# A change to a kernel

A Trainium2 kernel in raw Bass. Each change is traced through the code before it is run; then its result is given, and at the end why.

## The inputs

From the reference program:

~~~python
D_MODEL = 1024
BATCH = 1
SEQ = 256
DEPTH = 1
D_MIX = D_MODEL
CONV_W = D_MIX // 4
LRU_W = (D_MIX - CONV_W) // 2
GLA_V = D_MIX - CONV_W - LRU_W
CONV_K = 31
LRU_CONV_K = 4
LRU_BLOCKS = 6
LRU_BW = LRU_W // LRU_BLOCKS
LRU_C = 8.0
GLA_HEADS = 4
GLA_DV = GLA_V // GLA_HEADS
GLA_DK = GLA_DV // 2
GLA_RANK = 16
GLA_TAU = 16.0
GLA_CHUNK = 64
IN_WIDTH = 2 * CONV_W + 2 * LRU_W + 2 * GLA_HEADS * GLA_DK + GLA_V + GLA_RANK + GLA_V
N_GROUPS = 4
EXPERTS_PER_GROUP = 4
TOP_K = 2
D_EXPERT = D_MODEL // 2
EPS = 1e-6
GRID_W = 64
CTX_LEN = 256
RET_HEADS = 4
RET_QK_DIM = 128
RET_V_DIM = 256
RET_QK_WIDTH = RET_HEADS * RET_QK_DIM
RET_V_WIDTH = RET_HEADS * RET_V_DIM
RET_CHUNK = 128
ROPE_BASE = 10000.0
HY_WIDTH = 512
HY_SHORT = 3
HY_POS_DIM = 33
HY_BANDS = (HY_POS_DIM - 1) // 2
HY_FFN = 64
HY_DECAY_TARGET = 1e-2
HY_FAST_PCT = 0.3
HY_SLOW_PCT = 1.5
EXPERTS_PER_GROUP_2 = 8
N_EXPERTS = N_GROUPS * EXPERTS_PER_GROUP_2
EXPERT_HIDDEN = 512
MOE_BLOCK = 128
def setup_inputs(seed=0):
    out = dict(first_inputs(seed))
    for name, value in second_inputs(seed + 1).items():
        if name != "x":
            out[name + "_2"] = value
    return out
def setup_inputs(seed=0):
    import zlib
    import numpy as np
    out = dict(_drawn_inputs(seed))
    spreads = {}
    factors = {'g_mix': 6.458,
     'conv_dw_b': 6.959,
     'conv_ln_g': 8.0,
     'conv_ln_b': 8.0,
     'lru_conv_b': 6.719,
     'lru_b_a': 8.0,
     'lru_b_i': 8.0,
     'gla_b_gate': 8.0,
     'gla_norm_g': 8.0,
     'g_ffn': 4.647,
     'b_route_group': 8.0,
     'b_route_expert': 7.612,
     'g_final': 2.701,
     'norm1_g_2': 3.479,
     'norm2_g_2': 3.423,
     'b_in_2': 6.27,
     'hy_conv_b_2': 8.0,
     'hy_ffn_b1_2': 8.0,
     'hy_ffn_freq_2': 8.0,
     'hy_ffn_b2_2': 8.0,
     'router_group_b_2': 8.0,
     'router_expert_b_2': 8.0}
    for name, (base, spread) in spreads.items():
        noise = np.random.default_rng([zlib.crc32(name.encode()), seed]).standard_normal(out[name].shape)
        drawn = base * np.exp(spread * noise) if base else spread * noise
        out[name] = jnp.asarray(drawn.astype(out[name].dtype))
    for name, factor in factors.items():
        out[name] = (out[name] * factor).astype(out[name].dtype)
    return out
~~~

## The kernel

This version passes the check below. Parts that the changes do not touch are left out, as marked.

~~~python
from contextlib import ExitStack
import concourse.bass as bass
import numpy as np
from concourse import mybir
F32 = mybir.dt.float32
ALU = mybir.AluOpType
ACT = mybir.ActivationFunctionType
AX = mybir.AxisListType
P = 128
T = 256
TT = T // P
D = 1024
DK = D // P
# ... lines 14 to 16 left out
GH, GDK, GDV, GCH = 4, 48, 96, 64
# ... lines 18 to 22 left out
SLOTS = 6
SLAB = 4096
BANKS = 8
CAP = 64
WIN_CUTS = [(0, 512), (512, 896), (896, 1280), (1280, 1664), (1664, 2064), (2064, 2448)]
WOUT_CUTS = [(0, 384), (384, 768), (768, 1024)]
WIN2_ORDER = [512, 1024, 1536, 0, 2048, 2560, 3072, 3584, 4096, 4608, 5120, 5632, 6144]
COLS = [("c", 8), ("c2", 16), ("b_ada", 48), ("b_ada2", 48), ("g_mix", 8), ("conv_w", 62), ("conv_b", 2), ("ln_g", 2),
# ... lines 31 to 37 stand in the diff
    n_ += w_
NCOL = n_
def stream_plan():
    ada1 = [("ada1", j) for j in range(12)]
    ada2 = [("ada2", j) for j in range(12)]
    first = (ada1[0:4] + [("win", j) for j in range(6)] + ada1[4:12] + ada2[0:4] + [("wout", j) for j in range(3)]
             + ada2[4:12])
    second = ([("win2", j) for j in range(13)] + [("ret_o", 0), ("ret_o", 1), ("hy_o", 0), ("wout2", 0), ("wout2", 1)])
    return first, second
def bank_plan():
    names = ["n1_ss", "f1", "a1_0", "f2", "f3_00", "f3_01", "f3_10", "f3_11", "a1_1", "f4_0", "f4_1",
             "f5_0", "f5_1", "f5_2", "f5_3",
             "cvg", "cvv", "lrx01", "lrx2", "lry01", "lry2", "q01", "k01", "v0", "v1", "glr", "lgp", "og01", "og23",
# ... lines 51 to 57 left out
              "st0", "st1", "st2", "st3", "rk01", "rk23", "q2_01", "q2_23", "rq01", "rq23",
              "g01", "g23", "g45", "g67", "s0", "s1", "s2", "s3", "o0", "o1", "rs0", "o2", "rs1", "o3", "rs2", "rs3"]
    names += [f"hy{2 * j}" for j in range(6)] + [f"gr{2 * j}" for j in range(4)] + [f"gh{2 * j}" for j in range(4)]
# ... lines 61 to 66 stand in the diff
    for n in names:
        b = int(n[-1]) if n.startswith("moe") else at % BANKS
        at += not n.startswith("moe")
# ... lines 70 to 72 left out
def build(nc, a, out):
    first, second = stream_plan()
    place = bank_plan()
    N1 = len(first)
# ... lines 77 to 79 left out
    slab_no = {key: n for n, key in enumerate(first)}
    slab_no.update({key: N2 + n for n, key in enumerate(second)})
    with ExitStack() as ctx:
        def sb(name, shape):
            return ctx.enter_context(nc.sbuf_tensor(name, shape, F32))
        sems = {}
        def S(name):
            if name not in sems:
                sems[name] = ctx.enter_context(nc.semaphore(name.replace(" ", "_")))
            return sems[name]
# ... lines 90 to 92 left out
        landed = [S(f"landed{s}") for s in range(SLOTS)]
        freed = [S(f"freed{s}") for s in range(SLOTS)]
        ring = sb("ring", [P, SLOTS, SLAB])
        cols = sb("cols_sb", [P, NCOL])
        X = sb("X", [P, DK, T])
        H = sb("H", [P, DK, T])
        W = sb("W", [P, DK, T])
        HF = sb("HF", [P, 2, 2, HYW])
        marks = sb("marks", [P, 2 * P + CAP])
        ident = marks[:, 0:P]
        before = marks[:, P:2 * P]
        places = marks[:, 2 * P:2 * P + CAP]
        ones = sb("ones", [P, P])
        wr = sb("wr", [P, DK * 20 + DK * 36])
        root = sb("root", [P, T])
        rstd = sb("rstd", [P, T])
# ... lines 109 to 128 stand in the diff
            if len(shape) == 1:
                return v
            names = "abcd"[:len(shape)]
            return v.rearrange(f"p ({' '.join(names)}) -> p {' '.join(names)}",
                               **{k: s for k, s in zip(names[1:], shape[1:])})
        def col(name, i=0, n=1, rows=slice(0, P)):
            return cols[rows, AT[name] + i:AT[name] + i + n]
# ... lines 136 to 144 left out
        qT = view(24, 2, T, rows=PAIR)
        kT1 = view(26, 2, T, rows=PAIR)
        vtok = view(28, TT, GH * GDV)
        glr = view(31, T, rows=16)
        lgx = view(32, 2, T, rows=PAIR)
        bcum = view(34, 2, T, rows=PAIR)
        diff = view(36, 2, T, rows=PAIR)
        eb = view(38, 2, T, rows=PAIR)
        lruw = view(40, 2, LT, P)
        gmask = view(43, P)
        segm = view(43.5, T, rows=PAIR)
        glaw = view(44.5, 2, PAIR, rows=16)
        qz = view(46, GH, T, rows=PAIR)
        kin = view(50, 2, T, rows=PAIR)
# ... lines 159 to 165 stand in the diff
        deltas = view(14, HYW)
        basis = view(16, 2, TT, T)
        fw3 = view(20, 1024, rows=64)
        arg = view(24, T, rows=64)
        rnd = view(25, T, rows=64)
        hid1 = view(26, T, rows=64)
        hid2 = view(27, T, rows=64)
# ... lines 173 to 179 left out
        put = view(22, T)
# ... lines 181 to 196 left out
        brow = view(24, 1536, rows=1)
# ... lines 198 to 220 left out
        gla_root = view(56, GH, T, rows=GDV)
# ... lines 222 to 224 left out
        rv = {"gexp": route[:, 80:88].rearrange("p (t g) -> p t g", t=TT), "pexp": route[:, 256:258]}
# ... lines 226 to 229 left out
        def bank(name):
            return psum[place[name][0]]
        def wait_product(eng, name):
            b, use = place[name]
            eng.wait_ge(filled[b], use + 1)
        def gone(name):
            return drained[place[name][0]]
        def wait_taken(eng, name):
            b, use = place[name]
            eng.wait_ge(drained[b], use + 1)
        def wait_slab(eng, n):
            eng.wait_ge(landed[n % SLOTS], 32 * (n // SLOTS + 1))
        def used_up(eng, i, j, n0):
            n = n0 + 2 + j
            eng.wait_ge(freed[n % SLOTS], i + n // SLOTS + 1)
        def up_slab(e):
            return 3 * e - 2 if e else -1
        def slab(key, k, w, base=0):
            s = slab_no[key] % SLOTS
            return ring[:, s, base:base + k * w].rearrange("p (k w) -> p k w", k=k)
# ... lines 250 to 252 left out
        def experts(sp, m, w_gate, w_up, w_down, n0, count):
            by_expert = [w.rearrange("e (k p) f -> e p k f", p=P) for w in (w_gate, w_up, w_down)]
            def one(n, kind, which, turns=None):
                w = by_expert[kind]
                k = w.shape[2]
                s = n % SLOTS
                src = w[which].rearrange("o p k f -> p (o k) f")
                dst = ring[:, s, :].rearrange("p (k w) -> p k w", k=k)
                if turns is None:
                    sp.wait_ge(freed[s], n // SLOTS)
                else:
                    sp.wait_ge(freed[s], turns + n // SLOTS)
# ... lines 265 to 285 left out
        def _(sp):
            def load(n, halves):
                s = n % SLOTS
                if n >= SLOTS:
                    sp.wait_ge(freed[s], n // SLOTS)
                for dst, src in halves:
                    sp.dma_start(dst, src).then_inc(landed[s], 16)
            def columns(n, w, c0, c1):
                v = w.rearrange("(k p) f -> p k f", p=P)[:, :, c0:c1]
                d = ring[:, n % SLOTS, 0:8 * (c1 - c0)].rearrange("p (k w) -> p k w", k=8)
                load(n, [(d[:, 0:4], v[:, 0:4]), (d[:, 4:8], v[:, 4:8])])
            for key in first + second:
                n = slab_no[key]
# ... lines 299 to 307 left out
                elif kind == "wout":
# ... lines 309 to 311 left out
                    low = a["w_out"][640:1024, c0:c1].rearrange("(k p) f -> p k f", p=GDV)
                    load(n, [(ring[:, n % SLOTS, 0:5 * w].rearrange("p (k w) -> p k w", k=5), top),
                             (ring[0:GDV, n % SLOTS, 5 * w:9 * w].rearrange("p (k w) -> p k w", k=4), low)])
# ... lines 315 to 320 left out
                elif kind == "hy_o":
                    v = a["hy_w_o_2"].rearrange("(k p) f -> p k f", p=P)
                    d = ring[:, n % SLOTS, :].rearrange("p (k w) -> p k w", k=4)
                    load(n, [(d[:, 0:2], v[:, 0:2]), (d[:, 2:4], v[:, 2:4])])
            experts(sp, 2, a["expert_w1_2"], a["expert_w3_2"], a["expert_w2_2"], N3, E2)
# ... lines 326 to 331 stand in the diff
                wait_taken(pool_e, f"f5_{n}")
            pool_e.memset(k2z[:, :, :, :, :], 0.0).then_inc(S("heads zero"), 1)
            wait_taken(pool_e, "m1_ss")
            pool_e.memset(hypad[:, :, 0:1], 0.0)
            pool_e.memset(hypad[:, :, T + 1:T + 2], 0.0).then_inc(S("hyena pads zero"), 1)
        def readout_act(act, h):
# ... lines 338 to 343 left out
            nc.scalar.activation(root[:, :], bank(f"rs{h}")[:, 0:T], ACT.Sqrt, scale=1.0 / RDV,
                                 bias=col("eps")).then_inc(gone(f"rs{h}"), 1)
        @block.scalar
        def _(act):
            steps = [0]
            def link(ins):
# ... lines 350 to 355 stand in the diff
                                         ACT.Square).then_inc(S("squared"), 1)
            def norm_root(key):
                wait_product(act, key + "_ss")
                nc.scalar.activation(root[:, :], bank(key + "_ss")[:, 0:T], ACT.Sqrt, scale=1.0 / D,
                                     bias=col("eps")).then_inc(gone(key + "_ss"), 1)
            def modulate(key, dst, scales, shifts, ready):
                act.wait_ge(S("norm scaled"), NORM[key] + 1)
                for k in range(DK):
                    if shifts is None:
                        ins = nc.scalar.activation(dst[:, k, :], dst[:, k, :], ACT.Copy, scale=scales(k))
# ... lines 366 to 370 left out
            act.dma_start(X[:, :, :], a["xT"]).then_inc(S("x loaded"), 16)
            act.dma_start(view(12, 12 * T), a["fpack"]).then_inc(S("filter pack loaded"), 16)
            act.dma_start(marks[:, :], a["marks"]).then_inc(S("mixer pack loaded"), 16)
# ... lines 374 to 380 stand in the diff
            nc.scalar.activation(sml[:, 6:9], sml[:, 3:6], ACT.Ln).then_inc(S("softplus log"), 1)
            act.wait_ge(S("x loaded"), 16)
            squares("n1", X)
            norm_root("n1")
            act.wait_ge(S("filter pack loaded"), 16)
# ... lines 386 to 391 stand in the diff
            for n in range(4):
# ... lines 393 to 398 stand in the diff
                nc.scalar.activation(HF[:, n // 2, n % 2, :], bank(f"f5_{n}")[:, :], ACT.Copy,
                                     scale=1.0 / T).then_inc(gone(f"f5_{n}"), 1)
            wait_product(act, "cvg")
            nc.scalar.activation(cvsg, bank("cvg")[:, :].rearrange("p (a b) -> p a b", a=2),
                                 ACT.Sigmoid).then_inc(gone("cvg"), 1)
            for n, (t0, m) in {"lrx01": (0, 2), "lrx2": (2, 1)}.items():
                wait_product(act, n)
                nc.scalar.activation(lxpad[:, t0:t0 + m, LRU_K - 1:],
                                     bank(n)[:, 0:m * T].rearrange("p (a b) -> p a b", a=m),
                                     ACT.Copy).then_inc(gone(n), 1)
            for n, (t0, m) in {"lry01": (0, 2), "lry2": (2, 1)}.items():
                wait_product(act, n)
                nc.scalar.activation(gy[:, t0:t0 + m, :], bank(n)[:, 0:m * T].rearrange("p (a b) -> p a b", a=m),
                                     ACT.Gelu_apprx_tanh).then_inc(gone(n), 1)
            for n, dst in (("q01", qT), ("k01", kT1)):
                wait_product(act, n)
                nc.scalar.activation(dst, bank(n)[0:PAIR, :].rearrange("p (a b) -> p a b", a=2),
                                     ACT.Copy).then_inc(gone(n), 1)
            for tt in range(TT):
                wait_product(act, f"v{tt}")
                nc.scalar.activation(vtok[:, tt, :], bank(f"v{tt}")[:, 0:GH * GDV],
                                     ACT.Copy).then_inc(gone(f"v{tt}"), 1)
            wait_product(act, "glr")
            nc.scalar.activation(glr, bank("glr")[0:16, 0:T], ACT.Copy).then_inc(gone("glr"), 1)
            wait_product(act, "lgp")
            for pr in range(2):
                ins = nc.scalar.activation(lgx[:, pr, :], bank("lgp")[0:PAIR, pr * T:pr * T + T], ACT.Identity,
                                           bias=col("gla_b", pr, rows=slice(0, PAIR)))
            ins.then_inc(gone("lgp"), 1)
            wait_taken(act, "lgp")
            lnb = W[0:PAIR, 0:2, :]
# ... lines 430 to 435 stand in the diff
                nc.scalar.activation(ig[:, t, :], bank(f"lru{t}")[:, T:2 * T], ACT.Sigmoid,
                                     bias=col("lru_bi", t)).then_inc(gone(f"lru{t}"), 1)
            wait_taken(act, "lru2")
            act.wait_ge(S("softplus ready"), 1)
            for t in range(LT):
# ... lines 441 to 446 stand in the diff
            nc.scalar.activation(diff, diff, ACT.Exp, scale=1.0 / 16.0)
            nc.scalar.activation(gdec[:, :, :], bcum.rearrange("p a (c s) -> p a c s", s=GCH)[:, :, :, GCH - 1],
                                 ACT.Exp, scale=1.0 / 16.0).then_inc(S("gate powers ready"), 1)
            act.wait_ge(S("lru root arg"), 1)
            nc.scalar.activation(xc, xc, ACT.Sqrt, scale=2.0).then_inc(S("lru root ready"), 1)
            for n, h in (("og01", 0), ("og23", 2)):
                wait_product(act, n)
                nc.scalar.activation(sog[0:GDV, h:h + 2, :], bank(n)[0:GDV, :].rearrange("p (a b) -> p a b", a=2),
                                     ACT.Silu).then_inc(gone(n), 1)
            for n, h in (("o01", 0), ("o23", 2)):
                wait_product(act, n)
                nc.scalar.activation(W[0:GDV, 4 + h:6 + h, :], bank(n)[0:GDV, :].rearrange("p (a b) -> p a b", a=2),
                                     ACT.Square).then_inc(S("gla squared"), 1)
            for n, h in (("os01", 0), ("os23", 2)):
# ... lines 461 to 466 stand in the diff
            nc.scalar.activation(root[:, :], bank("var")[:, 0:T], ACT.Sqrt, scale=1.0 / CONV_W,
                                 bias=col("eps")).then_inc(gone("var"), 1)
            act.wait_ge(S("conv scaled"), 1)
            for t in range(CT):
                nc.scalar.activation(u2[:, t, :], u2[:, t, :], ACT.Silu, scale=col("ln_g", t),
                                     bias=col("ln_b", t)).then_inc(S("mix u ready"), 1)
            for n in X1:
                wait_taken(act, n)
            act.dma_start(HC, a["ctxT"]).then_inc(S("ctx loaded"), 16)
            act.dma_start(view(61, 1920), a["lpack"]).then_inc(S("late pack loaded"), 16)
# ... lines 477 to 486 stand in the diff
                nc.scalar.activation(rv["gexp"], rv["gexp"], ACT.Exp).then_inc(S("route group exp"), 1)
                act.wait_ge(S("route pair arg"), m + 1)
                nc.scalar.activation(rv["pexp"], rv["pexp"], ACT.Exp).then_inc(S("route pair exp"), 1)
            def by_token_copies(m):
                for n in range(4):
                    name = f"ht{m}_{n}"
                    wait_product(act, name)
                    nc.scalar.activation(htok[:, n // 2, 512 * (n % 2):512 * (n % 2) + 512], bank(name)[:, :],
                                         ACT.Copy).then_inc(gone(name), 1)
            def experts_act(m, n0, count):
                def gathered(i, e):
                    act.wait_ge(S(f"moe{m} gathered"), i * 2 + e + 1)
                    nc.scalar.activation(hexp[:, e % 2, :, :], psum[4][:, :].rearrange("p (a b) -> p a b", a=DK),
                                         ACT.Copy).then_inc(S(f"moe{m} tokens ready"), 1)
                def silu(i, e):
                    used_up(act, i, up_slab(e), n0)
                    nc.scalar.activation(sact[CAP:P, :], psum[5][0:CAP, :],
                                         ACT.Silu).then_inc(S(f"moe{m} silu ready"), 1)
                def turn(i, last=False):
                    for e in (0, 1):
# ... lines 507 to 509 left out
                        nc.scalar.activation(yexp[CAP * e:CAP * e + CAP, 0:512], psum[6][0:CAP, :],
                                             ACT.Copy).then_inc(S(f"moe{m} left half ready"), 1)
# ... lines 512 to 521 left out
                with act.If(crowded > 0):
                    with act.Fori(0, count) as e:
                        for f in range(4):
                            act.wait_ge(S(f"over{m} product"), e * 4 + f + 1)
# ... lines 526 to 531 stand in the diff
            squares("nf", X)
            norm_root("nf")
            modulate("nf", X, lambda k: col("g_final", k), None, "x3 ready")
            act.wait_ge(S("x3 ready"), 8)
# ... lines 536 to 538 left out
            def two(n, h, dst, func, bias=None, scale=1.0):
# ... lines 540 to 543 left out
                ins.then_inc(gone(n), 1)
# ... lines 545 to 550 left out
            for tt in range(TT):
                wait_product(act, f"kc{tt}")
                nc.scalar.activation(KC[:, tt, :], bank(f"kc{tt}")[:, :], ACT.Copy).then_inc(gone(f"kc{tt}"), 1)
            for half in range(2):
                for what, dst in (("vx", V), ("vc", VC)):
                    for tt in range(TT):
                        n = f"{what}{half}{tt}"
                        wait_product(act, n)
                        nc.scalar.activation(dst[:, tt, 512 * half:512 * half + 512], bank(n)[:, :],
                                             ACT.Copy).then_inc(gone(n), 1)
            act.wait_ge(S("log decay ready"), 1)
            for tt in range(TT):
                nc.scalar.activation(ctxdec[:, 0, :, tt], lgs[:, 3, 0:4], ACT.Exp, scale=col("rpos", tt))
                nc.scalar.activation(ctxdec[:, 1, :, tt], lgs[:, 3, 4:8], ACT.Exp,
                                     scale=col("pos", tt)).then_inc(S("ctx decay ready"), 1)
            for h in range(RH):
                wait_product(act, f"st{h}")
                nc.scalar.activation(S0[:, h, :, :], bank(f"st{h}")[:, :].rearrange("p (a b) -> p a b", a=2),
                                     ACT.Copy).then_inc(gone(f"st{h}"), 1)
            two("q2_01", 0, qraw, ACT.Identity, 0)
            two("q2_23", 2, qraw, ACT.Identity, 2)
            for j in range(4):
                two(f"g{2 * j}{2 * j + 1}", 2 * j, sg, ACT.Silu, 16 + 2 * j)
# ... lines 574 to 583 left out
            act.wait_ge(S("hyena pads zero"), 1)
            for j in range(6):
# ... lines 586 to 589 left out
                ins.then_inc(gone(f"hy{2 * j}"), 1)
# ... lines 591 to 595 left out
            for tt in range(TT):
                wait_product(act, f"zt{tt}")
                nc.scalar.activation(ztok[:, tt, :], bank(f"zt{tt}")[:, :], ACT.Copy).then_inc(gone(f"zt{tt}"), 1)
# ... lines 599 to 616 left out
        def _(dve):
# ... lines 618 to 622 left out
            def take(ins, name):
                ins.then_inc(gone(name), 1)
# ... lines 625 to 657 left out
            def ada1(p):
                wait_product(dve, f"a1_{p}")
                take(V_.tensor_tensor(mod1[:, 8 * p:8 * p + 8], bank(f"a1_{p}")[:, 0:8], col("b_ada", 8 * p, 8),
                                      ALU.add), f"a1_{p}")
            def ada2(p):
                wait_product(dve, f"a2_{p}")
# ... lines 664 to 676 left out
            for n in range(4):
# ... lines 678 to 680 left out
                V_.tensor_tensor(filt[:, n // 2, n % 2, :], bank(name)[:, :], decay[:, n // 2, :],
                                 ALU.mult).then_inc(gone(name), 1)
# ... lines 683 to 698 left out
            dve.wait_ge(S("pads zero"), 1)
# ... lines 700 to 740 left out
            dve.wait_ge(S("heads zero"), 1)
# ... lines 742 to 745 left out
            for h in range(GH):
                ins = V_.scalar_tensor_tensor(qz[:, h, :], qT[:, h // 2, :], col("head", h % 2, rows=slice(0, PAIR)),
# ... lines 748 to 763 left out
            ins.then_inc(gone("k2t"), 1)
            for n, h in (("sc01", 0), ("sc23", 2)):
                wait_product(dve, n)
                V_.tensor_tensor(sm[:, h:h + 2, :, :].rearrange("p a b c -> p (a b) c"),
                                 bank(n)[:, :].rearrange("p (a b) -> p a b", a=4),
                                 bc(gmask.unsqueeze(1), [P, 4, P]), ALU.mult).then_inc(gone(n), 1)
            for c in range(3):
                wait_product(dve, f"kv{c}")
                kv = bank(f"kv{c}")[0:PAIR, 0:4 * GDV].rearrange("p (a b) -> p a b", a=2)
# ... lines 773 to 780 left out
            for n, o, h in (("os01", "o01", 0), ("os23", "o23", 2)):
                wait_taken(dve, n)
                link(V_.reciprocal(gla_root[:, h:h + 2, :], gla_root[:, h:h + 2, :]))
                tmp = W[0:GDV, 4 + h:6 + h, :]
                take(V_.tensor_tensor(tmp, bank(o)[0:GDV, :].rearrange("p (a b) -> p a b", a=2),
                                      gla_root[:, h:h + 2, :], ALU.mult), o)
            wait_taken(dve, "og23")
            for h in range(GH):
                V_.scalar_tensor_tensor(sog[0:GDV, h, :], W[0:GDV, 4 + h, :], col("gla_g", h, rows=slice(0, GDV)),
                                        sog[0:GDV, h, :], ALU.mult, ALU.mult).then_inc(S("mix o ready"), 1)
# ... lines 791 to 798 left out
            ins.then_inc(gone("mu"), 1)
# ... lines 800 to 805 left out
            def add_to_x(names, gate, width=2):
                for j, n in enumerate(names):
# ... lines 808 to 812 left out
                    ins.then_inc(gone(n), 1)
# ... lines 814 to 818 left out
            def R(lo, n):
                return route[:, lo:lo + n]
            def R2(lo, m):
                return route[:, lo:lo + TT * m].rearrange("p (t m) -> p t m", t=TT)
            def routing(m, n, bias, tie):
                w = 4 + 4 * n
                L = R2(0, w)
                wait_product(dve, f"rt{m + 1}")
# ... lines 827 to 833 stand in the diff
                    link(V_.tensor_reduce(best, dst, AX.X, ALU.max))
                    link(V_.tensor_tensor(dst, dst, bc(best.unsqueeze(2), [P, TT, k]), ALU.is_equal))
                link(V_.tensor_reduce(gmax, L[:, :, 0:4], AX.X, ALU.max))
                V_.tensor_tensor(gexp, L[:, :, 0:4], bc(gmax.unsqueeze(2), [P, TT, 4]),
                                 ALU.subtract).then_inc(S("route group arg"), 1)
                one_hot(first, L[:, :, 0:4], gmax, "tie4", 4)
                es, m1, oh1, e2, m2, oh2 = R2(176, n), R(192, 2), R2(200, n), R2(216, n), R(232, 2), R2(240, n)
                for t in range(TT):
                    prod = route[:, 112:112 + 4 * n].rearrange("p (e g) -> p e g", g=4)
                    link(V_.tensor_tensor(prod, L[:, t, 4:].rearrange("p (g e) -> p e g", g=4),
                                          bc(first[:, t, :].unsqueeze(1), [P, n, 4]), ALU.mult))
# ... lines 845 to 847 left out
                link(V_.scalar_tensor_tensor(e2, oh1, -3.0e38, es, ALU.mult, ALU.add))
                link(V_.tensor_reduce(m2, e2, AX.X, ALU.max))
                one_hot(oh2, e2, m2, f"tie{n}", n)
# ... lines 851 to 857 stand in the diff
                                           bc(first[:, t, :].unsqueeze(2), [P, 4, n]),
                                           bc(both[:, t, :].unsqueeze(1), [P, 4, n]), ALU.mult)
                ins.then_inc(S("chosen"), 1)
                link(V_.tensor_reduce(gsum, gexp, AX.X, ALU.add))
                dve.wait_ge(S("route pair exp"), m + 1)
                w1, w2 = R(258, 2), R(260, 2)
# ... lines 864 to 870 left out
                for t in range(TT):
                    link(V_.tensor_tensor(comb[:, t, 0:4 * n].rearrange("p (g e) -> p g e", g=4),
                                          bc(first[:, t, :].unsqueeze(2), [P, 4, n]),
# ... lines 874 to 887 left out
            def experts_dve(m, n0, count):
# ... lines 889 to 897 left out
                def turn(i, last=False):
                    for e in (0, 1):
# ... lines 900 to 917 left out
                        if e:
                            dve.wait_ge(S(f"moe{m} turned"), i + 1)
                            V_.tensor_copy(put, psum[7][:, T:2 * T]).then_inc(S(f"moe{m} put ready"), 1)
# ... lines 921 to 941 left out
                for b in range(4, BANKS):
                    wait_product(dve, f"moe{m}_{b}")
# ... lines 944 to 992 left out
                    V_.tensor_scalar(Dm[:, jt, :], irow, col("pos1", jt), lgs[:, 4, 4 + h:5 + h],
                                     ALU.subtract, ALU.mult)
                    ins = V_.tensor_scalar(dtmp[:, jt, :], irow, col("pos1", jt), lgs[:, 3, h:h + 1],
                                           ALU.subtract, ALU.mult)
# ... lines 997 to 1020 left out
            for kt in range(2):
# ... lines 1022 to 1024 left out
                V_.tensor_tensor(Y[:, 1, kt, :], bank(zr)[:, :], HF[:, 1, kt, :], ALU.mult).then_inc(gone(zr), 1)
# ... lines 1026 to 1042 left out
            for j in range(4):
                n = f"ro{2 * j}"
                wait_product(dve, n)
                V_.tensor_tensor(H[:, 2 * j:2 * j + 2, :], bank(n)[:, :].rearrange("p (a b) -> p a b", a=2),
                                 sigR[:, 2 * j:2 * j + 2, :], ALU.mult).then_inc(gone(n), 1)
# ... lines 1048 to 1056 left out
            routing(1, 8, "br2", "tie8")
# ... lines 1058 to 1062 left out
        def _(pe):
            order = list(place)
            done = [0]
            def begin(name):
                while order[done[0]] != name:
                    assert order[done[0]].startswith("a"), (order[done[0]], name)
                    done[0] += 1
                done[0] += 1
                b, use = place[name]
                if use:
                    pe.wait_ge(drained[b], use)
                return psum[b]
            def end(ins, name):
                ins.then_inc(filled[place[name][0]], 1)
            def mm(out_, lhsT, rhs, start, stop):
                return nc.tensor.matmul(out_, lhsT, rhs, start=start, stop=stop)
            def ss(name, src_tiles, signal, base, per):
                b = begin(name)
                n = len(src_tiles)
                for k, t in enumerate(src_tiles):
                    if k % per == 0:
                        pe.wait_ge(S(signal), base + k // per + 1)
                    rows = t.shape[0]
                    ins = mm(b[0:rows, 0:T], ones[0:rows, 0:rows], t, k == 0, k == n - 1)
                end(ins, name)
# ... lines 1088 to 1105 stand in the diff
                        ins.then_inc(freed[slab_no[key] % SLOTS], 1)
            def free_and_end(ins, key, name):
                end(ins, name)
                pe.wait_ge(filled[place[name][0]], place[name][1] + 1)
                pe.sem_inc(freed[slab_no[key] % SLOTS], 1)
            def proj(name, w, c0, src, tiles, m=P, free=None, nk=DK):
                b = begin(name)
                for t in range(tiles):
                    for k in range(nk):
                        ins = mm(b[0:m, t * T:t * T + T], w[:, k, c0 + t * m:c0 + t * m + m], src[:, k, :],
# ... lines 1116 to 1118 left out
                else:
                    end(ins, name)
            def by_token(name, w, c0, width, src, tt, free=None, bias=None):
                b = begin(name)
                for k in range(DK):
                    ins = mm(b[:, 0:width], src[:, k, tt * P:tt * P + P], w[:, k, c0:c0 + width], k == 0,
                             k == DK - 1 and bias is None)
                if bias is not None:
                    ins = mm(b[:, 0:width], ones[0:1, :], bias, False, True)
                if free:
                    free_and_end(ins, free, name)
                else:
                    end(ins, name)
            pe.wait_ge(S("ones set"), 1)
            norm("n1")
# ... lines 1134 to 1140 stand in the diff
            end(mm(b[0:64, 0:T], fw2, hid1, True, True), "f2")
            pe.wait_ge(S("sine ready"), 2)
            for tt in range(TT):
                for half in range(2):
                    b = begin(f"f3_{tt}{half}")
                    end(mm(b[:, :], hid2[:, tt * P:tt * P + P], fw3[:, half * HYW:half * HYW + HYW], True, True),
                        f"f3_{tt}{half}")
            ada(1, 1)
            pe.wait_ge(S("filter abs"), 4)
            for half in range(2):
                b = begin(f"f4_{half}")
                for tt in range(TT):
                    ins = mm(b[:, :], ones[:, :], absf[:, tt, half, :], tt == 0, tt == TT - 1)
                end(ins, f"f4_{half}")
            pe.wait_ge(S("filter pair ready"), 1)
            for n in range(4):
                ri, kt = n // 2, n % 2
                b = begin(f"f5_{n}")
                for tt in range(TT):
                    ins = mm(b[:, :], basis[:, ri, tt, kt * P:kt * P + P], absf[:, tt, ri, :], tt == 0, tt == TT - 1)
                end(ins, f"f5_{n}")
            pe.wait_ge(S("h1 ready"), DK)
            keys = [("win", j) for j in range(6)]
            ws = [slab(k, 8, c1 - c0) for k, (c0, c1) in zip(keys, WIN_CUTS)]
            def arrived(key):
                wait_slab(pe, slab_no[key])
# ... lines 1167 to 1177 left out
            proj("k01", ws[3], GH * GDK, H, 2, m=PAIR, free=keys[3])
            arrived(keys[4])
            for tt in range(TT):
                by_token(f"v{tt}", ws[4], 0, GH * GDV, H, tt)
            proj("glr", ws[4], GH * GDV, H, 1, m=16, free=keys[4])
            pe.wait_ge(S("mixer pack loaded"), 48)
            wait_taken(pe, "glr")
            b = begin("lgp")
            for pr in range(2):
                ins = mm(b[0:PAIR, pr * T:pr * T + T], glaw[:, pr, :], glr, True, True)
            end(ins, "lgp")
            arrived(keys[5])
            proj("og01", ws[5], 0, H, 2, m=GDV)
            proj("og23", ws[5], 2 * GDV, H, 2, m=GDV, free=keys[5])
            ada(1, 2)
            pe.wait_ge(S("lru conv ready"), 1)
            for t in range(LT):
                b = begin(f"lru{t}")
                for g in range(2):
                    ins = mm(b[:, g * T:g * T + T], lruw[:, g, t, :], xc[:, t, :], True, True)
                end(ins, f"lru{t}")
            ada(1, 3)
            pe.wait_ge(S("gla keys ready"), 1)
            b = begin("k2t")
# ... lines 1202 to 1206 left out
            end(ins, "k2t")
            pe.wait_ge(S("gla queries ready"), 1)
            for h in range(GH):
                if h % 2 == 0:
                    b = begin(f"sc{h}{h + 1}")
                for tt in range(TT):
                    o = (2 * (h % 2) + tt) * P
                    s = slice(tt * P, tt * P + P)
                    ins = mm(b[:, o:o + P], kin[:, h // 2, s], qz[:, h, s], True, True)
                if h % 2:
                    end(ins, f"sc{h - 1}{h}")
            wait_taken(pe, "k2t")
            wait_taken(pe, "v1")
            for c in range(3):
                b = begin(f"kv{c}")
                for pr in range(2):
                    ins = mm(b[0:PAIR, pr * 192:pr * 192 + 192], k2z[:, c // 2, c % 2, pr, :],
                             vtok[:, c // 2, pr * 192:pr * 192 + 192], True, True)
                end(ins, f"kv{c}")
# ... lines 1226 to 1256 left out
            pe.wait_ge(S("mix o ready"), GH)
            mix = ([u2[:, t, :] for t in range(CT)] + [gy[:, t, :] for t in range(LT)]
                   + [sog[0:GDV, h, :] for h in range(GH)])
            for k in range(8):
# ... lines 1261 to 1268 left out
                for n, src in enumerate(mix):
                    rows = src.shape[0]
# ... lines 1271 to 1273 left out
                if k in (2, 7):
                    if k == 7:
                        free_and_end(ins, key, "wo67")
                    else:
                        ins.then_inc(freed[slab_no[key] % SLOTS], 1)
# ... lines 1279 to 1312 left out
            def experts_pe(m, n0, count):
# ... lines 1314 to 1318 left out
                def weights(i, j, k):
                    n = n0 + 2 + j
                    pe.wait_ge(landed[n % SLOTS], i * 32 + 32 * (n // SLOTS + 1))
# ... lines 1322 to 1329 left out
                def gate_up(i, e):
                    pe.wait_ge(S(f"moe{m} tokens ready"), i * 2 + e + 1)
                    ws = [weights(i, up_slab(e) - 1 + half, DK) for half in range(2)]
                    for k in range(DK):
                        for half in range(2):
                            ins = mm(psum[5][CAP * half:CAP * half + CAP, :], hexp[:, e % 2, k, :], ws[half][:, k, :],
                                     k == 0, k == DK - 1)
                            if k == DK - 1:
                                ins.then_inc(freed[(n0 + 1 + up_slab(e) + half) % SLOTS], 1)
# ... lines 1339 to 1344 left out
                def down(i, e, j):
# ... lines 1346 to 1353 left out
                    ins.then_inc(freed[(n0 + 2 + j) % SLOTS], 1)
                def turn(i, last=False):
# ... lines 1356 to 1369 left out
                    pe.wait_ge(S(f"moe{m} put ready"), i + 1)
# ... lines 1371 to 1524 left out
            for c in range(HYT):
                if c % 2 == 0:
                    b = begin(f"yt{c}")
                for n in range(4):
                    ri, kt = n // 2, n % 2
                    ins = mm(b[:, (c % 2) * T:(c % 2) * T + T], Y[:, ri, kt, c * P:c * P + P], mcs[:, ri, kt, :],
                             n == 0, n == 3)
                if c % 2:
                    end(ins, f"yt{c - 1}")
            pe.wait_ge(S("readout ready"), RH)
            for j in range(2):
                key = ("ret_o", j)
                w = slab(key, 8, 512)
# ... lines 1538 to 1542 left out
            w = slab(key, 4, 1024)
# ... lines 1544 to 1547 left out
            for j in range(2):
                key = ("wout2", j)
                w = slab(key, 8, 512)
# ... lines 1551 to 1561 left out
def packs(i):
# ... lines 1563 to 1565 left out
    def padded(v, rows=P):
        v = np.asarray(v)
        out = np.zeros((rows,) + v.shape[1:], f)
# ... lines 1569 to 1575 left out
    p = np.arange(P)
    t = np.arange(T)
    c = np.zeros((P, NCOL), f)
    def put(name, v):
        c[:, AT[name]:AT[name] + v.shape[1]] = v
    put("c", cols_of(i["c"], 8))
    both = np.stack([i["c_2"].reshape(8, P), i["c_ctx_2"].reshape(8, P)], 1)
    put("c2", both.reshape(16, P).T)
    put("b_ada", cols_of(i["b_ada"], 48))
    put("b_ada2", cols_of(i["ada_b_2"], 48))
    put("g_mix", cols_of(i["g_mix"], 8))
    put("conv_w", taps(i["conv_dw_w"][0], CT))
    put("conv_b", cols_of(i["conv_dw_b"], 2))
    put("ln_g", cols_of(i["conv_ln_g"], 2))
    put("ln_b", cols_of(i["conv_ln_b"], 2))
    put("lru_w", taps(i["lru_conv_w"][0], LT))
    for name, key in (("lru_b", "lru_conv_b"), ("lru_ba", "lru_b_a"), ("lru_bi", "lru_b_i"), ("lam", "lru_lam")):
        put(name, cols_of(i[key], 3))
    put("gla_b", padded(i["gla_b_gate"][0].reshape(2, PAIR).T))
    put("gla_g", padded(i["gla_norm_g"][0].reshape(GH, GDV).T))
    for name, key in (("g_ffn", "g_ffn"), ("g_final", "g_final"), ("g1", "norm1_g_2"), ("g2", "norm2_g_2"),
                      ("g_out", "final_norm_g_2")):
        put(name, cols_of(i[key], 8))
    put("b_in", cols_of(i["b_in_2"], 52))
    put("decay", spread(i["ret_decay_logit_2"][0]))
    put("hy_w", taps(i["hy_conv_w_2"][0], 12))
    put("hy_b", cols_of(i["hy_conv_b_2"], 12))
    for name, key in (("f_b1", "hy_ffn_b1_2"), ("f_freq", "hy_ffn_freq_2"), ("f_b2", "hy_ffn_b2_2")):
        put(name, padded(i[key].reshape(64, 1)))
    put("skip", cols_of(i["hy_skip_2"], 4))
    put("br1", spread(np.concatenate([i["b_route_group"].reshape(-1), i["b_route_expert"].reshape(-1)])))
    put("br2", spread(np.concatenate([i["router_group_b_2"].reshape(-1), i["router_expert_b_2"].reshape(-1)])))
    times = (np.arange(T, dtype=f) / T).astype(f)
    put("neg_t", -times.reshape(TT, P).T)
    pos = (p[:, None] + P * np.arange(TT)[None, :]).astype(f)
    put("pos", pos)
    put("rpos", T - 1 - pos)
    put("pos1", pos + 1)
    put("tie4", spread(np.arange(4, 0, -1).astype(f)))
    put("tie8", spread(np.arange(8, 0, -1).astype(f)))
    rows = np.arange(P)[:, None]
# ... lines 1617 to 1622 stand in the diff
    phase = (f(2.0 * np.pi) * times[:, None] * bands[None, :]).astype(f)
    feats = np.concatenate([times[:, None], np.cos(phase), -np.sin(phase)], -1).astype(f)
    slow, fast = abs(np.log(1e-2)) / 1.5, abs(np.log(1e-2)) / 0.3
# ... lines 1626 to 1630 left out
    basis = np.stack([tiles(np.cos(w_tau)), tiles(-np.sin(w_tau))], 1).astype(f)
    mcs = np.stack([tiles(np.cos(w_mid)), tiles(-np.sin(w_mid))], 1).astype(f)
# ... lines 1633 to 1641 left out
    for g, key in enumerate(("lru_w_a", "lru_w_i")):
# ... lines 1643 to 1649 left out
    inv = (f(10000.0) ** (-np.arange(32, dtype=f) / f(32))).astype(f)
    ang = np.zeros((P, T), f)
    for blk in range(4):
        where = (t // 64 if blk < 2 else t % 64).astype(f)
        ang[32 * blk:32 * blk + 32] = (inv[:, None] * where[None, :]).astype(f)
# ... lines 1655 to 1657 left out
    lpack = np.concatenate([mcs.reshape(P, -1), np.cos(ang), sign * np.sin(ang), perm,
                            np.broadcast_to(t[None, :] + 1, (P, T))], 1).astype(f)
    marks = np.concatenate([np.eye(P), p[:, None] < p[None, :], np.broadcast_to(np.arange(CAP), (P, CAP))],
                           1).astype(f)
# ... lines 1662 to 1686 left out
~~~

## The check

Each version is built for the chip and then run in the instruction-level simulator with its race detector on. The run must end, and the outputs must be finite and agree with the reference within bounds. A version can fail by a data race, a semaphore race, a deadlock, NaN or inf, wrong values, a read of memory that it has not written, or a refusal by the build. The simulator fills memory that was never written with NaN and refuses most reads of bytes that still belong to an earlier tile.

## Change 1, to the kernel above

~~~diff
--- before.py
+++ after.py
@@ -31,7 +31,7 @@
         ("ln_b", 2), ("lru_w", 12), ("lru_b", 3), ("lru_ba", 3), ("lru_bi", 3), ("lam", 3), ("gla_b", 2), ("gla_g", 4),
         ("g_ffn", 8), ("g_final", 8), ("g1", 8), ("g2", 8), ("b_in", 52), ("decay", 8), ("hy_w", 36), ("hy_b", 12),
         ("f_b1", 1), ("f_freq", 1), ("f_b2", 1), ("skip", 4), ("g_out", 8), ("br1", 20), ("br2", 36),
-        ("eps", 1), ("head", 2), ("neg_t", 2), ("pos", 2), ("rpos", 2), ("pos1", 2), ("tie4", 4), ("tie8", 8)]
+        ("eps", 1), ("head", 2), ("neg_t", 2), ("pos", 2), ("rpos", 2), ("pos1", 2), ("tie4", 4), ("tie8", 8), ("sel", 3)]
 AT, n_ = {}, 0
 for name_, w_ in COLS:
     AT[name_] = n_
@@ -61,6 +61,8 @@
     names += ["zt0", "zt1", "zr0", "zi0", "zr1", "zi1", "yt0", "yt2"]
     names += [f"ro{2 * j}" for j in range(4)] + [f"ho{2 * j}" for j in range(4)] + [f"w2_{2 * j}" for j in range(4)]
     names += ["m2_ss", "rt2", "ht2_0", "ht2_1", "ht2_2", "ht2_3", "rk2", "fl2"] + [f"moe2_{b}" for b in range(BANKS)] + ["mf_ss"]
+    names = [x for n in names for x in
+             ([f"r{n[1]}_{2 * int(n[3])}", f"r{n[1]}_{2 * int(n[3]) + 1}", n] if n[:3] in ("a1_", "a2_") else [n])]
     place = {}
     used = [0] * BANKS
     at = 0
@@ -109,20 +111,20 @@
         mod1 = sb("mod1", [P, 48])
         mod2 = sb("mod2", [P, 48, 2])
         gs = sb("gs", [P, 5, DK])
-        cact = sb("cact", [P, 24])
+        cact = sb("cact", [P, DK, 32])
         lgs = sb("lgs", [P, 5, 8])
         sml = sb("sml", [P, 24])
         lru_scale = sb("lru_scale", [P, 2, LT])
         gdec = sb("gdec", [PAIR, 2, 4])
         ctxdec = sb("ctxdec", [P, 2, RH, TT])
         backb = sb("backb", [P, RH])
-        route = sb("route", [P, 304])
+        route = sb("route", [P, 280])
         comb = sb("comb", [P, TT, 32])
         rank = sb("rank", [P, TT, 32])
         over = sb("over", [P, TT, 32])
         n_over = sb("n_over", [P, 2])
         flag = ctx.enter_context(nc.sbuf_tensor("flag", [P, 1], mybir.dt.int32))
-        pool = sb("pool", [P, 69 * T])
+        pool = sb("pool", [P, 68 * T + T // 2])
         def view(tile, *shape, rows=P):
             n = int(np.prod(shape))
             v = pool[0:rows, int(tile * T):int(tile * T) + n]
@@ -159,7 +161,7 @@
         k2z = view(52, TT, 2, 2, PAIR)
         sm = view(56, GH, TT, P)
         states = view(60, 3, 2, 2 * GDV, rows=PAIR)
-        sog = view(65, GH, T)
+        sog = view(64.5, GH, T)
         feats = view(12, T, rows=33)
         fw1 = view(13, 64, rows=33)
         fw2 = view(13.25, 64, rows=64)
@@ -326,6 +328,7 @@
         @block.gpsimd
         def _(pool_e):
             pool_e.memset(ones[:, :], 1.0).then_inc(S("ones set"), 1)
+            pool_e.memset(cact[:, :, :], 0.0).then_inc(S("c zero"), 1)
             pool_e.memset(upad[:, :, 0:CONV_K - 1], 0.0)
             pool_e.memset(lxpad[:, :, 0:LRU_K - 1], 0.0).then_inc(S("pads zero"), 1)
             for n in range(4):
@@ -350,6 +353,12 @@
                 steps[0] += 1
                 ins.then_inc(S("scalar step"), 1)
                 act.wait_ge(S("scalar step"), steps[0])
+            def rows(which, *parts):
+                for j in [2 * p + h for p in parts for h in (0, 1)]:
+                    name = f"r{which}_{j}"
+                    wait_product(act, name)
+                    nc.scalar.activation(ring[:, slab_no[(f"ada{which}", j)] % SLOTS, 0:512], bank(name)[:, :],
+                                         ACT.Copy).then_inc(gone(name), 1)
             def squares(key, src):
                 for j in range(4):
                     nc.scalar.activation(W[:, 2 * j:2 * j + 2, :], src[:, 2 * j:2 * j + 2, :],
@@ -374,7 +383,10 @@
             act.dma_start(view(40, 1408), a["mpack"]).then_inc(S("mixer pack loaded"), 16)
             act.dma_start(wr[:, :], a["wr"]).then_inc(S("mixer pack loaded"), 16)
             act.wait_ge(S("cols loaded"), 16)
-            nc.scalar.activation(cact[:, :], col("c", 0, 24), ACT.Silu).then_inc(S("c ready"), 1)
+            act.wait_ge(S("c zero"), 1)
+            nc.scalar.activation(cact[:, :, 0], col("c", 0, 8), ACT.Silu).then_inc(S("c ready"), 1)
+            nc.scalar.activation(cact[:, :, 1:3], col("c2", 0, 16).rearrange("p (k n) -> p k n", k=DK),
+                                 ACT.Silu).then_inc(S("c ready"), 1)
             link(nc.scalar.activation(sml[:, 0:3], col("lam", 0, 3), ACT.Abs))
             nc.scalar.activation(sml[:, 0:3], sml[:, 0:3], ACT.Exp, scale=-1.0).then_inc(S("softplus exp"), 1)
             act.wait_ge(S("softplus arg"), 1)
@@ -386,6 +398,7 @@
             for tt in range(TT):
                 nc.scalar.activation(decay[:, tt, :], deltas, ACT.Exp,
                                      scale=col("neg_t", tt)).then_inc(S("decay ready"), 1)
+            rows(1, 0)
             for h, dst in enumerate((hid1, hid2)):
                 act.wait_ge(S("sine argument"), h + 1)
                 nc.scalar.activation(dst, arg, ACT.Sin).then_inc(S("sine ready"), 1)
@@ -393,6 +406,7 @@
                 wait_taken(act, f"f3_{n // 2}{n % 2}")
                 nc.scalar.activation(absf[:, n // 2, n % 2, :], filt[:, n // 2, n % 2, :],
                                      ACT.Abs).then_inc(S("filter abs"), 1)
+            rows(1, 1)
             modulate("n1", H, lambda k: gs[:, 0, k:k + 1], lambda k: mod1[:, k:k + 1], "h1 ready")
             for n in range(4):
                 wait_product(act, f"f5_{n}")
@@ -430,6 +444,7 @@
             link(nc.scalar.activation(lnb, lgx, ACT.Abs))
             link(nc.scalar.activation(lnb, lnb, ACT.Exp, scale=-1.0))
             nc.scalar.activation(lnb, lnb, ACT.Ln, bias=1.0).then_inc(S("gate log ready"), 1)
+            rows(1, 2)
             for t in range(LT):
                 wait_product(act, f"lru{t}")
                 nc.scalar.activation(rg[:, t, :], bank(f"lru{t}")[:, 0:T], ACT.Sigmoid, bias=col("lru_ba", t))
@@ -441,6 +456,7 @@
                 nc.scalar.activation(ag[:, t, :], rg[:, t, :], ACT.Exp, scale=lru_neg(t))
             for t in range(LT):
                 nc.scalar.activation(rg[:, t, :], rg[:, t, :], ACT.Tanh, scale=lru_pos(t)).then_inc(S("lru decay"), 1)
+            rows(1, 3)
             act.wait_ge(S("gate sums ready"), 2)
             nc.scalar.activation(eb, bcum, ACT.Exp, scale=1.0 / 16.0)
             nc.scalar.activation(kin, bcum, ACT.Exp, scale=-1.0 / 16.0)
@@ -461,6 +477,8 @@
                 wait_product(act, n)
                 nc.scalar.activation(gla_root[:, h:h + 2, :], bank(n)[0:GDV, :].rearrange("p (a b) -> p a b", a=2),
                                      ACT.Sqrt, scale=1.0 / GDV, bias=col("eps", rows=slice(0, GDV))).then_inc(gone(n), 1)
+            rows(1, 4, 5)
+            rows(2, 0, 1)
             wait_taken(act, "mu")
             nc.scalar.activation(W[:, 2:4, :], u2, ACT.Square).then_inc(S("conv squared"), 1)
             wait_product(act, "var")
@@ -477,10 +495,12 @@
             act.dma_start(brow, a["brow"]).then_inc(S("late pack loaded"), 16)
             squares("n2", X)
             norm_root("n2")
+            rows(2, 2)
             modulate("n2", H, lambda k: gs[:, 1, k:k + 1], lambda k: mod1[:, 24 + k:25 + k], "h2 ready")
             act.wait_ge(S("ctx loaded"), 16)
             squares("nc", HC)
             norm_root("nc")
+            rows(2, 3)
             modulate("nc", HC, lambda k: gs[:, 2, k:k + 1], lambda k: mod2[:, k, 1:2], "ctx ready")
             def routing(m):
                 act.wait_ge(S("route group arg"), m + 1)
@@ -526,6 +546,7 @@
                             nc.scalar.activation(oact, psum[4][:, 0:T], ACT.Silu).then_inc(S(f"over{m} silu"), 1)
             by_token_copies(1)
             routing(0)
+            rows(2, 4, 5)
             experts_act(1, N1, E1)
             for b in range(4):
                 wait_taken(act, f"moe1_{b}")
@@ -827,7 +848,7 @@
                 take(V_.tensor_tensor(L, bank(f"rt{m + 1}")[:, 0:TT * w].rearrange("p (t m) -> p t m", t=TT),
                                       bc(col(bias, 0, w).unsqueeze(1), [P, TT, w]), ALU.add), f"rt{m + 1}")
                 gmax, gexp, gsum = R(72, 2), rv["gexp"], R(90, 2)
-                first, tmp, best = R2(104, 4), R2(280, n), R(94, 2)
+                first, tmp, best = R2(104, 4), R2(264, n), R(94, 2)
                 def one_hot(dst, src, top, names_, k):
                     link(V_.tensor_tensor(dst, src, bc(top.unsqueeze(2), [P, TT, k]), ALU.is_equal))
                     link(V_.tensor_tensor(dst, dst, bc(col(names_, 0, k).unsqueeze(1), [P, TT, k]), ALU.mult))
@@ -851,7 +872,7 @@
                 V_.tensor_tensor(rv["pexp"], m2, m1, ALU.subtract).then_inc(S("route pair arg"), 1)
                 dve.wait_ge(S("route group exp"), m + 1)
                 E = 4 * n
-                both = R2(280, n)
+                both = R2(264, n)
                 link(V_.tensor_tensor(both, oh1, oh2, ALU.add))
                 for t in range(TT):
                     ins = V_.tensor_tensor(over[:, t, 0:E].rearrange("p (g e) -> p g e", g=4),
@@ -1088,18 +1109,24 @@
             def norm(key):
                 ss(key + "_ss", [W[:, k, :] for k in range(DK)], "squared", 4 * NORM[key], 2)
             def ada(which, p):
+                for j in (2 * p, 2 * p + 1):
+                    key, name = (f"ada{which}", j), f"r{which}_{j}"
+                    wait_slab(pe, slab_no[key])
+                    b = begin(name)
+                    w = slab(key, DK, 512)
+                    for k in range(DK):
+                        g = 32 * (k % 4)
+                        ins = mm(b[g:g + 32, :], cact[:, k, :], w[:, k, :], k < 4, k >= 4)
+                    end(ins, name)
                 name = f"a{which}_{p}"
                 b = begin(name)
-                n = which
                 for j in (2 * p, 2 * p + 1):
                     key = (f"ada{which}", j)
-                    wait_slab(pe, slab_no[key])
-                    w = slab(key, 8, 512)
+                    wait_taken(pe, f"r{which}_{j}")
+                    row = slab(key, 1, 512)
                     for f in range(4):
-                        o = (4 * (j % 2) + f) * n
-                        for k in range(DK):
-                            rhs = cact[:, k:k + 1] if which == 1 else cact[:, 8 + 2 * k:10 + 2 * k]
-                            ins = mm(b[:, o:o + n], w[:, k, f * P:f * P + P], rhs, k == 0, k == DK - 1)
+                        o = (4 * (j % 2) + f) * which
+                        ins = mm(b[:, o:o + which], row[:, 0, f * P:f * P + P], col("sel", which - 1, which), True, True)
                     if j % 2:
                         free_and_end(ins, key, name)
                     else:
@@ -1134,7 +1161,7 @@
             pe.wait_ge(S("filter pack loaded"), 16)
             b = begin("f1")
             end(mm(b[0:64, 0:T], fw1, feats, True, True), "f1")
-            pe.wait_ge(S("c ready"), 1)
+            pe.wait_ge(S("c ready"), 2)
             ada(1, 0)
             pe.wait_ge(S("sine ready"), 1)
             b = begin("f2")
@@ -1617,6 +1644,7 @@
     put("head", (((rows // GDK == 0) | (rows // GDK == 1)) * (rows // GDK == np.arange(2)[None, :])
                  * float(GDK) ** -0.5).astype(f))
     put("eps", np.full((P, 1), EPS, f))
+    put("sel", (rows % 32 == np.arange(3)[None, :]).astype(f))
     def by_feature(x):
         return np.ascontiguousarray(x.reshape(T, DK, P).transpose(2, 1, 0))
     bands = np.linspace(1e-4, 15, 16, dtype=f)
~~~

### Trace

1. Hunks in order, no judgement.
   - COLS gains `("sel", 3)`; NCOL grows by 3.
   - `bank_plan` puts two names `r{w}_{2p}`, `r{w}_{2p+1}` ahead of every `a{w}_{p}`; many later bank numbers shift.
   - `cact` goes from [P,24] to [P,8,32], `route` from 304 to 280, `pool` from 69T to 68.5T, `sog` from tile 65 to 64.5.
   - Pool engine: memset of `cact`, "c zero" +1.
   - ACT: helper `rows(which, *parts)` copies bank `r..` into the slab's slot, columns 0:512, then increments `gone(name)`.
   - ACT: two Silu writes into `cact`, each "c ready" +1.
   - ACT: calls to `rows` at (1,0), (1,1), (1,2), (1,3), (1,4,5), (2,0,1), (2,2), (2,3), (2,4,5).
   - DVE routing: `R2(280, n)` becomes `R2(264, n)` twice.
   - PE: `ada` in two phases; "c ready" is waited for 2.
   - packs: `sel` is written.

2. Is `sel` right, and written before its read? `put("sel", rows % 32 == [0,1,2])` fills [P,3] of the cols pack. PE reads it only after "c ready" ≥ 2, which ACT raises after "cols loaded" ≥ 16. For which=1 `col("sel", 0, 1)` selects rows 0,32,64,96. For which=2 `col("sel", 1, 2)` selects rows 1 and 2 of each quadrant. The order holds.

3. Arithmetic of the row phase. `cact[:, k, 0]` is c, `cact[:, k, 1:3]` the c2 pair, and 3:32 stay zero from the memset. k=0..3 write quadrants 0,32,64,96 with start true; k=4..7 return to the same quadrants with start false. Does the start at g=32 clear the sums at g=0? The Trainium skill's PSUM page gives the cleared zone as the bank times the written 32-partition quadrants, so the four groups are independent. All 128 partitions are written, so ACT reads no unwritten row. The selection matmul sums the four partials: k=0+4, 1+5, 2+6, 3+7. `o = (4*(j%2)+f)*which` equals the old offset. Values agree.

4. Legality: lhsT [128,32], rhs [128,512], output 32 partitions by 512 fp32, exactly one 2 KiB bank. The second phase has lhsT [128,128], rhs [128,1 or 2]. ACT copies fp32 PSUM to SBUF. All of these are legal.

5. Ring overwrite. ACT writes `ring[:, slot, 0:512]`, the k=0 weights. `wait_product` waits on the increment of the k=7 matmul, and matmuls complete in order, so every weight read has finished. PE then runs `wait_taken(pe, r..)` before reading `row`, and the slab is freed only after the selection matmuls. No race here.

6. `cact` memset against Silu: ACT waits `S("c zero")` ≥ 1. Closed by that line.

7. Layout: `states` is 60 plus 3·2·192 = 1152 floats = 4.5 tiles, ending at 64.5, exactly where `sog` begins; `sog` ends at 68.5. The `lpack` view is 61 + 7.5 = 68.5. Route: 264 + 16 = 280, and the pieces at 256..262 (`pexp`, `w1`, `w2`) lie below 264. `states` and `sog` do not overlap, nor do these pieces of `route`.

8. Space, in floats. Columns add to 463. Ring 24576, X/H/W 6144, HF 2048, marks 320, ones 128, wr 448, root and rstd 512, mod1 and mod2 144, gs 40, cact 256, lgs/sml/lru_scale/gdec/ctxdec/backb 98, route 280, comb/rank/over 192, n_over and flag 3, pool 17536. The sum is 53188 floats, 212752 bytes, against about 212,800. Fewer than 100 bytes are left from the printed tensors. Rounding small tensors to 32 bytes would add 80. Tensors on lines left out are unknown, so nothing printed shows a refusal.

9. New bank numbers, counting names from 0: n1_ss 0, f1 1, r1_0 2, r1_1 3, a1_0 4, f2 5, f3_00..f3_11 6..9, r1_2 10, r1_3 11, a1_1 12, f4_0/1 13/14, f5_0..3 15..18, cvg 19, cvv 20, lrx01 21, lrx2 22, lry01 23, lry2 24, q01 25, k01 26, v0 27, v1 28, glr 29, lgp 30, og01 31, og23 32. Then the list is left out, but `begin` asserts that PE follows it, skipping only names that start with "a". PE's printed order is ada(1,2), lru0..2, ada(1,3). That gives r1_4 33, r1_5 34, a1_2 35, lru0..2 36..38, r1_6 39, r1_7 40.

10. Now that PE blocks on ACT inside `ada`, can each `rows` call be reached?
   - ada(1,0): r1_0 and r1_1 are first uses of banks 2 and 3. ACT reaches `rows(1, 0)` after n1_ss and decay, neither of which needs later PE work.
   - ada(1,1): r1_2 on bank 2 needs r1_0 drained, done. ACT reaches `rows(1, 1)` after four filter abs steps, which need the f3 products issued earlier. a1_1 on bank 4 needs a1_0 taken by DVE. It proceeds.
   - ada(1,2): r1_4 on bank 1 needs q01 drained, r1_5 on bank 2 needs k01, a1_2 on bank 3 needs v0. ACT drains all three before `rows(1, 2)`. It proceeds.
   - lru0..2 on banks 4,5,6 need v1, glr, lgp, all drained.

11. ada(1,3): `begin("r1_6")`, index 39, is bank 7. Bank 7's earlier users are f3_01 (7), f5_0 (15), lry01 (23), og01 (31), so r1_6 has use 4 and PE waits `drained[7]` ≥ 4. f3_01, f5_0 and lry01 supply 3. The fourth is og01's, and its increment is the ACT Silu in `for n, h in (("og01", 0), ("og23", 2))` with `.then_inc(gone(n), 1)`.

12. Where does that Silu stand on ACT? After `rows(1, 3)`, "gate sums ready", the gate exponentials, "lru root arg" and the Sqrt. ACT enters `rows(1, 3)` first and runs `wait_product(act, "r1_6")`, `filled[7]` ≥ 5. With og01 done `filled[7]` is 4; the fifth comes from r1_6's k=7 matmul, which PE has not issued. So PE waits for ACT's og01 drain and ACT waits for PE's r1_6. In the old plan a1_3 was 6 names after og01, on another bank, and ACT took no part in it. The distance is now exactly 8.

13. Could something else raise `drained[7]`? DVE only waits for og23 (`wait_taken(dve, "og23")`), and each printed drain belongs to its own name. No conditional branch precedes this point. r1_7 (40, bank 0) meets og23 the same way.

14. Later `rows` calls, briefly: `rows(1, 4, 5)` and the `rows(2, …)` calls sit beyond this point, and much of PE's order there is left out; they are never reached.

15. Weighing: values, layout, ring reuse and the cact handshake hold, and the space sum fits on printed tensors with a small unknown. The circular wait on bank 7 is certain on every schedule, since both sides are in-order streams. The forecast is a deadlock, PE at `begin("r1_6")` and ACT in `rows(1, 3)`.

Verdict before the run: it deadlocks (chance of passing: 3 in 100).

### Result

The version deadlocked.

~~~text
DeadlockException: Deadlock detected!
simulate(): machine quiescent with 51 timeline(s) still parked — deadlock:
  core 0 I-101: parked on SemWait { wait: SyncWait { sync_type: semaphore, id: 122, ant_name: Some("freed0"), wait_mode: sem_ge_imm, wait_value: Some(3), wait_reg: None }, receive_overhead_ns: 0 }
  core 0 I-1297: parked on SemWait { wait: SyncWait { sync_type: semaphore, id: 159, ant_name: Some("gate_powers_ready"), wait_mode: sem_ge_imm, wait_value: Some(1), wait_reg: None }, receive_overhead_ns: 11 }
  core 0 I-2663: parked on SemWait { wait: SyncWait { sync_type: semaphore, id: 115, ant_name: Some("drained7"), wait_mode: sem_ge_imm, wait_value: Some(4), wait_reg: None }, receive_overhead_ns: 29 }
[cut]
~~~

## Trying a fix

Steps 11 and 12 found it: `drained7` ≥ 4 is PE's wait in `begin("r1_6")`, short of og01's drain. `freed0` ≥ 3 is the load behind it. The wait for `gate_powers_ready` follows from ACT's stop in `rows(1, 3)`. The og Silus must precede that call.

~~~diff
--- before.py
+++ after.py
@@ -457,5 +457,4 @@
             for t in range(LT):
                 nc.scalar.activation(rg[:, t, :], rg[:, t, :], ACT.Tanh, scale=lru_pos(t)).then_inc(S("lru decay"), 1)
-            rows(1, 3)
             act.wait_ge(S("gate sums ready"), 2)
             nc.scalar.activation(eb, bcum, ACT.Exp, scale=1.0 / 16.0)
@@ -464,10 +463,11 @@
             nc.scalar.activation(gdec[:, :, :], bcum.rearrange("p a (c s) -> p a c s", s=GCH)[:, :, :, GCH - 1],
                                  ACT.Exp, scale=1.0 / 16.0).then_inc(S("gate powers ready"), 1)
-            act.wait_ge(S("lru root arg"), 1)
-            nc.scalar.activation(xc, xc, ACT.Sqrt, scale=2.0).then_inc(S("lru root ready"), 1)
             for n, h in (("og01", 0), ("og23", 2)):
                 wait_product(act, n)
                 nc.scalar.activation(sog[0:GDV, h:h + 2, :], bank(n)[0:GDV, :].rearrange("p (a b) -> p a b", a=2),
                                      ACT.Silu).then_inc(gone(n), 1)
+            rows(1, 3)
+            act.wait_ge(S("lru root arg"), 1)
+            nc.scalar.activation(xc, xc, ACT.Sqrt, scale=2.0).then_inc(S("lru root ready"), 1)
             for n, h in (("o01", 0), ("o23", 2)):
                 wait_product(act, n)
~~~

PE issues og01 and og23 before `ada(1, 3)`, so their Silus can free banks 7 and 0 before ACT waits for r1_6 and r1_7. The gate exponentials stay ahead of them and release the engine parked on `gate_powers_ready`. The call also precedes the wait for "lru root arg". The new risk is an earlier write of `sog` over a hidden view; the later `rows` calls against left-out PE lines may hide a second deadlock. Passing is somewhat likelier than not. Chance of passing: 62 in 100.

The patched version passed the check.

The run confirms that PE and ACT get past r1_6 and r1_7 and that the earlier `sog` write is harmless in the simulator; the patched version was not run on a chip. The patch cures the fault and keeps the change. The copies in `rows(1, 3)`, and PE behind them, now come after the wait for "gate sums ready" too. Calling `rows(1, 3)` after both the og Silus and the Sqrt on `xc` might also do, but rests on left-out DVE lines.

## Why change 1 failed

The deciding rule comes from the code: each of two in-order streams waits for an increment that the other issues only later. Before the change ACT waited for no product of `ada`. By PE's printed order, the bank of `a1_3` was last used by `glr`, whose drain stands on ACT before the og Silus, so PE's wait for that bank closed no circle. A chip would hang as well (not run), since the skill pages have each engine run its own stream and synchronize only through semaphores.

The trace in hindsight. The forecast before the first run was right, and steps 11 and 12 decided it. Step 9 places `r1_4` to `r1_7` from PE's printed order because part of the name list is left out; the printed wait on bank 7 agrees with it. The first version was built and ran until it deadlocked, which settles the space doubt of step 8. The pass of the patched version, which keeps the layout, `cact`, `sel` and ring reuse, bears out the values of step 3 in the simulator. It also shows that the later `rows` calls of step 14 can be reached once this deadlock is gone. The overlap claim for `route` in step 7 leaned partly on left-out lines. The second meeting in step 13, `r1_7` with `og23` on bank 0, is gone from the patched version because both Silus now run before `rows(1, 3)`.

To carry over. When products are added to a rotating bank plan and another engine must drain them, list for each product, new or shifted, the previous user of its bank. Check that the engine that releases that user can do so without first waiting, directly or through another engine, for the product itself.
